# A change to a kernel

A Trainium2 kernel in raw Bass. Each change is traced through the code before it is run; then its result is given, and at the end why.

## The inputs

From the reference program:

~~~python
D_MODEL = 1024
BATCH = 1
SEQ = 256
DEPTH = 4
N_MIXERS = 3
EPS = 1e-6
N_NORMS = 6
D_FF = 2816
CONV_W = 3
ATT_HEADS = 16
ATT_HD = 64
DILATION_PAIRS = ((128, 1), (512, 4), (2048, 16))
N_GROUPS = len(DILATION_PAIRS)
ATT_BLOCK = 128
ROPE_THETA = 500000.0
ROT_DIM = ATT_HD // 4
ML_HEADS = 4
ML_DQK = 128
ML_DV = D_MODEL // ML_HEADS
ML_CHUNK = 64
ML_PROJ = 2 * ML_HEADS * ML_DQK + 2 * ML_HEADS * ML_DV + 2 * ML_HEADS
N_CONV_LAYERS = (DEPTH + 2) // 3
N_ATTN_LAYERS = (DEPTH + 1) // 3
N_MLSTM_LAYERS = DEPTH // 3
kernel_name = "hybrid_conv_dilattn_mlstm_macaron"
_drawn_inputs = setup_inputs
def setup_inputs(seed: int = 0) -> dict:
    key = jax.random.key(seed)
    ks = jax.random.split(key, 18)
    D = D_MODEL
    def w(k, shape, fan_in):
        return jax.random.normal(k, shape, jnp.float32) * fan_in ** -0.5
    return {
        "x": jax.random.normal(ks[0], (BATCH, SEQ, D), jnp.float32),
        "norm_g": 1.0 + 0.05 * jax.random.normal(ks[1], (DEPTH, N_NORMS, D), jnp.float32),
        "ffn1_wg": w(ks[2], (DEPTH, D, D_FF), D),
        "ffn1_wu": w(ks[3], (DEPTH, D, D_FF), D),
        "ffn1_wd": w(ks[4], (DEPTH, D_FF, D), D_FF),
        "ffn2_wg": w(ks[5], (DEPTH, D, D_FF), D),
        "ffn2_wu": w(ks[6], (DEPTH, D, D_FF), D),
        "ffn2_wd": w(ks[7], (DEPTH, D_FF, D), D_FF),
        "conv_w_in": w(ks[8], (N_CONV_LAYERS, D, 3 * D), D),
        "conv_k": w(ks[9], (N_CONV_LAYERS, CONV_W, D), CONV_W),
        "conv_w_out": w(ks[10], (N_CONV_LAYERS, D, D), D),
        "attn_w_in": w(ks[11], (N_ATTN_LAYERS, D, N_GROUPS * 3 * ATT_HEADS * ATT_HD), D),
        "attn_w_out": w(ks[12], (N_ATTN_LAYERS, ATT_HEADS * ATT_HD, D), ATT_HEADS * ATT_HD),
        "mlstm_w_in": w(ks[13], (N_MLSTM_LAYERS, D, ML_PROJ), D),
        "mlstm_b_i": 0.01 * jax.random.normal(ks[14], (N_MLSTM_LAYERS, ML_HEADS), jnp.float32),
        "mlstm_b_f": jnp.linspace(3.0, 6.0, ML_HEADS, dtype=jnp.float32)[None, :]
                     + 0.01 * jax.random.normal(ks[15], (N_MLSTM_LAYERS, ML_HEADS), jnp.float32),
        "mlstm_w_out": w(ks[16], (N_MLSTM_LAYERS, ML_HEADS * ML_DV, D), ML_HEADS * ML_DV),
    }
def setup_inputs(seed=0):
    import zlib
    import numpy as np
    out = dict(_drawn_inputs(seed))
    spreads = {}
    factors = {'mlstm_b_i': 56.402}
    for name, (base, spread) in spreads.items():
        noise = np.random.default_rng([zlib.crc32(name.encode()), seed]).standard_normal(out[name].shape)
        drawn = base * np.exp(spread * noise) if base else spread * noise
        out[name] = __import__('jax').numpy.asarray(drawn.astype(out[name].dtype))
    for name, factor in factors.items():
        out[name] = (out[name] * factor).astype(out[name].dtype)
    return out
~~~

## The kernel

This version passes the check below. Parts that the changes do not touch are left out, as marked.

~~~python
from contextlib import ExitStack
import concourse.bass as bass
from concourse import mybir
F32 = mybir.dt.float32
F32R = mybir.dt.float32r
ALU = mybir.AluOpType
ACT = mybir.ActivationFunctionType
P = 128
D = 1024
SEQ = 256
TILES = SEQ // P
DEPTH = 4
D_FF = 2816
EPS = 1e-6
KD = D // P
CHUNK = 256
CHUNKS = D_FF // CHUNK
FT = CHUNK // P
BLOCKS = D_FF // P
EARLY = 4
PIECE = 2048
RAW = 3
RING = 6
CONV_W = 3
CONV_STEPS = D // 256
GROUPS = ((128, 1), (512, 4), (2048, 16))
NG = len(GROUPS)
HD = 64
ROT = HD // 4
QUARTERS = 4
QH = 4
QP = 3 * NG
# ... lines 33 to 35 left out
NEG = -1e30
MASK_LOW = -3e38
# ... lines 38 to 41 left out
ATT_PIECES = QUARTERS * QP + OUT_PIECES
ML_PIECES = 12 + OUT_PIECES
LAYER_KINDS = ("conv", "att", "ml", "conv")
KINDS = [k for mixer in LAYER_KINDS for k in ("ffn", mixer, "ffn")]
COUNT = {"ffn": FFN_PIECES, "conv": CONV_PIECES, "att": ATT_PIECES, "ml": ML_PIECES}
# ... lines 47 to 55 stand in the diff
def block_piece(i):
    return {4: 4, 5: 6}.get(i, i + i // 2 - 1) if i < BLOCKS - 2 else 3 * CHUNKS - 5 + i - (BLOCKS - 2)
def down_piece(c):
    return {0: 5, CHUNKS - 3: 3 * CHUNKS - 3, CHUNKS - 2: 3 * CHUNKS - 2, CHUNKS - 1: 3 * CHUNKS - 1}.get(c, 3 * c + 4)
def build(nc, x_in, gains, stream, gate_w, gate_b, conv_k, ident_in, rope_in, att_mask_in, ml_mask_in,
          tri_in, out):
    with ExitStack() as ctx:
        def sb(name, shape, dt=F32):
            return ctx.enter_context(nc.sbuf_tensor(name, shape, dt))
        def sem(name):
            return ctx.enter_context(nc.semaphore(name))
        ps = ctx.enter_context(nc.psum_tensor("ps", [P, 8, 512], F32))
# ... lines 68 to 81 left out
        ident = sb("ident", [P, P])
        region = sb("region", [P, REGION])
        used = [0]
        def from_region(shape, dt=F32):
            n = 1
            for s in shape:
                n *= s
            a = region[:, used[0]:used[0] + n]
            used[0] += n
            assert used[0] <= REGION, used[0]
            if dt is not F32:
                a = a.bitcast(dt)
            if len(shape) == 2:
                a = a.rearrange("p (a b) -> p a b", a=shape[0])
            if len(shape) == 3:
                a = a.rearrange("p (a b c) -> p a b c", a=shape[0], b=shape[1])
            return a
        conv_kT = sb("conv_kT", [P, 2, CONV_W, KD])
        rope = sb("rope", [P, TILES, 2, QH * ROT])
        att_mask = sb("att_mask", [P, NG, 2 * P])
# ... lines 102 to 108 left out
        oT_hi = sb("oT_hi", [P, KD, SEQ], F32R)
        oT_lo = sb("oT_lo", [P, KD, SEQ], F32R)
# ... lines 111 to 118 left out
        piece_used = sem("piece_used")
# ... lines 120 to 138 left out
        hT_split = sem("hT_split")
        oT_high_done = sem("oT_high_done")
        oT_split = sem("oT_split")
# ... lines 142 to 147 stand in the diff
        proj_copied = sem("proj_copied")
        rope_products = sem("rope_products")
        rope_done = sem("rope_done")
        qkT_in_psum = sem("qkT_in_psum")
        qkT_done = sem("qkT_done")
        scores_ready = sem("scores_ready")
        masked = sem("masked")
        max_ready = sem("max_ready")
        exp_done = sem("exp_done")
        recip_done = sem("recip_done")
        probs_ready = sem("probs_ready")
        pT_in_psum = sem("pT_in_psum")
        pT_done = sem("pT_done")
        o_ready = sem("o_ready")
# ... lines 162 to 185 left out
        stored = sem("stored")
        CONSTS = 16 * 7
        used[0] = 0
# ... lines 189 to 194 stand in the diff
        qk = from_region([2, TILES * QH * HD]).rearrange("p a (t c) -> p a t c", t=TILES)
        rope_c, rope_s = ([from_region([QH, ROT]) for _ in range(TILES)] for _ in range(2))
        qT = from_region([NG, 2, SEQ])
        kT = from_region([NG, 2, SEQ])
        v = from_region([NG, TILES, QH * HD])
        probs = [from_region([NG, 3 * P]) for _ in range(2)]
        smax = from_region([2, 2])
        nmax = from_region([2, 2])
        den = from_region([2, 2])
        rden = from_region([2, 2])
# ... lines 205 to 235 left out
        def conv_no(sub):
            return KINDS[:sub].count("conv")
        OT = {"ffn": 0, "conv": CONV_STEPS, "att": 2 * QUARTERS, "ml": NH}
        def ot_before(sub):
            return sum(OT[k] for k in KINDS[:sub])
        def early(i):
            return i % 2, i // 2
        H_SPLITS = EARLY // 2 + BLOCKS - EARLY
# ... lines 244 to 283 left out
        def _(pe):
# ... lines 285 to 288 left out
            def weights_ready(p):
                pe.wait_ge(piece_split, p + 1)
# ... lines 291 to 303 left out
            def ffn(sub):
# ... lines 305 to 389 left out
                for t in range(TILES):
                    for c in range(CHUNKS - 3, CHUNKS):
                        if t == 0:
                            pe.wait_ge(hT_split, s0 + splits_up_to(FT * c + 1))
                        down(c, w0 + down_piece(c), t)
            def project_out(sub):
                p0 = w_of(sub + 1) - OUT_PIECES
                pe.wait_ge(oT_split, ot_before(sub + 1))
                for t in range(TILES):
                    tok = slice(t * P, (t + 1) * P)
                    for q in range(OUT_PIECES):
                        slot = (p0 + q) % RING
                        weights_ready(p0 + q)
                        for k4 in range(4):
                            k, cols = 4 * (q % 2) + k4, slice(k4 * 512, (k4 + 1) * 512)
                            last = products(ps[:, Y_BANK + 2 * t + q // 2, :], oT_hi[:, k, tok], oT_lo[:, k, tok],
                                            w_high[:, slot, cols], w_low[:, slot, cols], k == 0, k == KD - 1)
                        if t == 1:
                            last.then_inc(piece_used, 1)
                    if t == 0:
                        last.then_inc(y_ready, 1)
            def features_first(slot, bank):
                for j in range(2):
                    for k in range(KD):
                        cols = slice(k * 256 + j * P, k * 256 + (j + 1) * P)
                        last = products(ps[:, bank, j * SEQ:(j + 1) * SEQ], w_high[:, slot, cols],
                                        w_low[:, slot, cols], xT_high[:, k, :], xT_low[:, k, :],
                                        k == 0, k == KD - 1)
                return last
            def tokens_first(slot, acc, t):
                for k in range(KD):
                    tok, cols = slice(t * P, (t + 1) * P), slice(k * 256, (k + 1) * 256)
                    last = products(acc, xT_high[:, k, tok], xT_low[:, k, tok], w_high[:, slot, cols],
                                    w_low[:, slot, cols], k == 0, k == KD - 1)
                return last
            def conv(sub):
                w0 = w_of(sub)
# ... lines 427 to 509 stand in the diff
                for t in range(TILES):
                    transpose_x(sub, t)
                    x_ready(sub, t)
# ... lines 513 to 520 left out
                def feature_piece(i):
                    weights_ready(w0 + i)
                    features_first((w0 + i) % RING, i % 4).then_inc(piece_used, 1)
                def token_piece(i):
# ... lines 525 to 528 left out
                    last.then_inc(piece_used, 1)
                def scores(n):
                    if n >= 2:
                        pe.wait_ge(a_ready, n - 1)
                    nc.tensor.matmul(ps[:, 6 + n % 2, 0:P], mqT[:, n, 0:P], mkT[:, n, 0:P], start=True, stop=True)
                    nc.tensor.matmul(ps[:, 6 + n % 2, P:3 * P], mqT[:, n, P:2 * P], mkT[:, n, :], start=True,
                                     stop=True).then_inc(ml_scores, 1)
# ... lines 536 to 596 left out
        def _(act):
            act.dma_start(ident[:, :], ident_in).then_inc(ident_landed, 16)
            act.dma_start(gain[:, 1, :], gains[0].partition_broadcast(P)).then_inc(gain_landed, 16)
            def high(p, turn=0):
                if p >= PIECES:
                    return
                act.wait_ge(raw_landed[p % RAW], 16 * (p // RAW + 1) + 32 * turn)
                if p >= RING:
                    act.wait_ge(piece_used, p - RING + 1 + RING * turn)
                nc.scalar.activation(w_high[:, p % RING, :], raw[:, p % RAW, :], ACT.Copy).then_inc(piece_high, 1)
# ... lines 607 to 674 left out
            def ffn(sub):
# ... lines 676 to 706 left out
                for i in range(BLOCKS - 4, BLOCKS):
                    silu_of(sub, i)
                    if i < BLOCKS - 1:
                        high(w0 + block_piece(i) + 5)
                    h_high(sub, i)
                high(w0 + FFN_PIECES + 1)
# ... lines 713 to 775 stand in the diff
                nc.scalar.activation(gw_high[:, :, :], gw_raw[:, :, :], ACT.Copy).then_inc(gw_high_done, 1)
                act.wait_ge(gate_step, 3)
                nc.scalar.activation(exp_f, neg_abs, ACT.Exp).then_inc(gate_exp, 1)
                act.wait_ge(gate_exp, 1)
                nc.scalar.activation(ln_f, exp_f, ACT.Ln, bias=1.0).then_inc(gate_ln, 1)
                def copy_out(i):
                    act.wait_ge(piece_used, w0 + i + 1)
                    if i < 4:
                        to = (mqT if i < 2 else mkT)[:, 2 * (i % 2):2 * (i % 2) + 2, :].rearrange("p a b -> p (a b)")
                        nc.scalar.activation(to, ps[:, i % 4, :], ACT.Copy, scale=1.0 if i < 2 else DQK ** -0.5)\
                          .then_inc(ml_copied, 1)
                    elif i < 8:
                        nc.scalar.activation(mv[:, i - 4, :, :].rearrange("p a b -> p (a b)"), ps[:, i % 4, :],
                                             ACT.Copy).then_inc(ml_copied, 1)
                    else:
                        nc.scalar.activation(mog[:, i - 8, :, :].rearrange("p a b -> p (a b)"), ps[:, i % 4, :],
                                             ACT.Sigmoid).then_inc(ml_copied, 1)
                def decay_of(n):
# ... lines 794 to 796 left out
                    if n == 0:
                        act.wait_ge(ml_floor_sum, 1)
                        nc.scalar.activation(floor_e, floor_in, ACT.Exp).then_inc(ml_floor, 1)
                    nc.scalar.activation(decay[:, n % 2, 0:P], masked_row(n, 0), ACT.Exp, bias=neg_m[:, n, 0:1])
                    nc.scalar.activation(decay[:, n % 2, P:3 * P], masked_row(n, 1), ACT.Exp,
                                         bias=neg_m[:, n, 1:2]).then_inc(decay_ready, 1)
                def copy_aT(n):
                    act.wait_ge(aT_in_psum, n + 1)
                    nc.scalar.activation(aT[:, n, :], ps[:, 4 + n % 2, 0:3 * P], ACT.Copy).then_inc(aT_done, 1)
                def o_high(n):
                    act.wait_ge(mhT_in_psum, n + 1)
                    nc.scalar.activation(oT_hi[:, 2 * n:2 * n + 2, :].rearrange("p a b -> p (a b)"), ps[:, 4 + n % 2, :],
                                         ACT.Copy).then_inc(oT_high_done, 1)
# ... lines 810 to 838 left out
        def _(dve):
            nc.vector.memset(minus_half[:, :], -0.5).then_inc(consts_set, 1)
            nc.vector.memset(ones[:, :], 1.0).then_inc(consts_set, 1)
            def low(p, turn=0):
                if p >= PIECES:
                    return
                dve.wait_ge(piece_high, p + 1 + RING * turn)
                nc.vector.tensor_tensor(w_low[:, p % RING, :], raw[:, p % RAW, :], w_high[:, p % RING, :],
                                        ALU.subtract).then_inc(piece_split, 1)
# ... lines 848 to 912 left out
            def ffn(sub):
# ... lines 914 to 949 left out
                low(w0 + FFN_PIECES + 1)
                low(w0 + FFN_PIECES + 2)
            def conv(sub):
                w0, layer = w_of(sub), conv_no(sub)
                n0, o0 = CONV_STEPS * layer, ot_before(sub)
# ... lines 955 to 968 stand in the diff
                        for e in range(2):
                            k = conv_kT[:, layer, j, 2 * s + e:2 * s + e + 1]
                            shifted = cu[:, e, CONV_W - 1 - j:CONV_W - 1 - j + SEQ]
                            if j == 0:
                                tap = nc.vector.tensor_scalar(z[:, e, :], shifted, k, None, ALU.mult)
                            else:
                                dve.wait_ge(tap_done, taps + 2 * (j - 1) + e + 1)
# ... lines 976 to 987 stand in the diff
                                            ALU.subtract).then_inc(oT_split, 1)
                low(p + 7)
# ... lines 990 to 1047 stand in the diff
                dve.wait_ge(gw_high_done, 1)
                nc.vector.tensor_tensor(gw_low[:, :, :], gw_raw[:, :, :], gw_high[:, :, :], ALU.subtract).then_inc(gw_split, 1)
                dve.wait_ge(gates_in_psum, 1)
                for t in range(TILES):
# ... lines 1052 to 1056 left out
                nc.vector.tensor_scalar(neg_f, forget, -1.0, None, ALU.mult).then_inc(gate_step, 1)
# ... lines 1058 to 1060 left out
                nc.vector.scalar_tensor_tensor(out=lf, in0=forget, scalar=0.0, in1=ln_f, op0=ALU.min,
                                               op1=ALU.subtract).then_inc(lf_ready, 1)
# ... lines 1063 to 1067 left out
                nc.vector.tensor_tensor(r_col, gates[:, :, 0:NH], cum, ALU.subtract).then_inc(gate_step, 1)
# ... lines 1069 to 1087 left out
                nc.vector.tensor_scalar(neg_m, rmax, 0.0, -1.0, ALU.max, ALU.mult).then_inc(ml_max_ready, 1)
# ... lines 1089 to 1121 left out
                def o_low(n):
                    dve.wait_ge(oT_high_done, o0 + n + 1)
                    nc.vector.tensor_tensor(oT_lo[:, 2 * n:2 * n + 2, :].rearrange("p a b -> p (a b)"),
                                            ps[:, 4 + n % 2, :], oT_hi[:, 2 * n:2 * n + 2, :].rearrange("p a b -> p (a b)"),
                                            ALU.subtract).then_inc(oT_split, 1)
# ... lines 1127 to 1145 left out
        def _(pool):
            pool.wait_ge(consts_set, 1)
            steps = [0]
            def rstd(to, mean, n, arrived, value, done):
                pool.wait_ge(arrived, value)
                nc.gpsimd.tensor_scalar(mean_eps[:, n:n + 1], mean, EPS, None, ALU.add).then_inc(eps_added, 1)
                steps[0] += 1
                pool.wait_ge(eps_added, steps[0])
                nc.gpsimd.tensor_tensor(to, mean_eps[:, n:n + 1], minus_half[:, :], ALU.pow).then_inc(done, 1)
# ... lines 1155 to 1164 left out
def lay_out(inputs):
    import numpy as np
    w = {k: np.asarray(v) for k, v in inputs.items()}
    stream = np.empty((PIECES, P, PIECE), np.float32)
    def columns(m, c, n):
        return m[:, c:c + n].reshape(KD, P, n).transpose(1, 0, 2)
# ... lines 1171 to 1174 left out
    for sub, kind in enumerate(KINDS):
        p, n = BASE[sub], done[kind]
        done[kind] += 1
        if kind == "ffn":
# ... lines 1179 to 1187 left out
            for c in range(CHUNKS):
                stream[p + down_piece(c)] = wd[c * CHUNK:(c + 1) * CHUNK].reshape(FT, P, D).transpose(1, 0, 2).reshape(P, PIECE)
        elif kind == "conv":
            for s in range(CONV_STEPS):
                for part, third in enumerate((1, 2, 0)):
                    stream[p + 3 * s + part] = columns(w["conv_w_in"][n], third * D + 256 * s, 256).reshape(P, PIECE)
# ... lines 1194 to 1201 stand in the diff
                stream[p + i] = columns(w["mlstm_w_in"][n], 256 * i, 256).reshape(P, PIECE)
            put_out(p + 12, w["mlstm_w_out"][n])
    gate_w = np.ascontiguousarray(columns(w["mlstm_w_in"][0], 12 * 256, 2 * NH))
# ... lines 1205 to 1209 left out
    rope = np.ascontiguousarray(tables.reshape(TILES, P, 2, QH * ROT).transpose(1, 0, 2, 3))
    q, k = np.arange(P)[:, None], np.arange(P)[None, :]
    att_mask = np.full((P, NG, 2 * P), NEG, np.float32)
# ... lines 1213 to 1233 left out
~~~

## The check

Each version is built for the chip and then run in the instruction-level simulator with its race detector on. The run must end, and the outputs must be finite and agree with the reference within bounds. A version can fail by a data race, a semaphore race, a deadlock, NaN or inf, wrong values, a read of memory that it has not written, or a refusal by the build. The simulator fills memory that was never written with NaN and refuses most reads of bytes that still belong to an earlier tile. The race detector takes semaphore waits and drains, with what follows from them, as order. Queue order serves between TensorE's matmuls and transposes, except in the row-tile case below; on another engine it does not order a compute instruction's write after an earlier compute instruction's read, whatever the distance. It also counts as data races, when nothing orders them, two engines on one PSUM bank and 32-partition quadrant, reads included; two matmuls from different row tiles of one tiling mode into one bank and quadrant; and two Pool instructions in which different Q7 cores both read or both write the same 16 partitions, the cores being counted from each operand's start partition. A wait on an engine's compute instruction covers its earlier compute instructions. Most reads of SBUF or PSUM bytes last written under another tensor's name are refused, padding included.

## Change 1, to the kernel above

~~~diff
--- before.py
+++ after.py
@@ -47,9 +47,11 @@
 BASE = [sum(COUNT[k] for k in KINDS[:n]) for n in range(len(KINDS) + 1)]
 PIECES = BASE[-1]
 SUBLAYERS = len(KINDS)
+QK = 2 * NG
 GU_BANK = 0
 T_BANK = 2
 Y_BANK = 4
+O_BANK = (1, 0)
 CONV_BANKS = ((4, 5, 0), (1, 6, 7))
 def early_piece(c):
     return 2 * c
@@ -142,6 +144,10 @@
         c_copied = sem("c_copied")
         pads_zeroed = sem("pads_zeroed")
         cu_ready = sem("cu_ready")
+        conv_tile0 = sem("conv_tile0")
+        token_copied = sem("token_copied")
+        token_cu_ready = sem("token_cu_ready")
+        step0_in_psum = sem("step0_in_psum")
         tap_done = sem("tap_done")
         conv_ready = sem("conv_ready")
         proj_ready = sem("proj_ready")
@@ -189,6 +195,7 @@
         c_sb = from_region([2, SEQ])
         cu = from_region([2, SEQ + 2])
         z = from_region([2, SEQ])
+        c_tok, cu_tok, b_tok = (from_region([TILES, 256]) for _ in range(3))
         used[0] = 0
         pT = from_region([NG, 3 * P])
         used[0] = 0
@@ -427,83 +434,115 @@
                 for t in range(TILES):
                     transpose_x(sub, t)
                     x_ready(sub, t)
-                for s in range(CONV_STEPS):
+                    for part in range(3):
+                        weights_ready(w0 + part)
+                        last = tokens_first((w0 + part) % RING, ps[:, CONV_BANKS[t][part], 0:256], t)
+                        last.then_inc(conv_tile0 if t == 0 else piece_used, 1)
+                for s in range(1, CONV_STEPS):
                     for part in range(3):
                         p = w0 + 3 * s + part
+                        if p == w0 + 3:
+                            pe.wait_ge(token_copied, 4 * conv_no(sub) + 1)
                         weights_ready(p)
-                        features_first(p % RING, CONV_BANKS[s % 2][part]).then_inc(piece_used, 1)
+                        features_first(p % RING, CONV_BANKS[(s + 1) % 2][part]).then_inc(piece_used, 1)
+                        if p == w0 + 3:
+                            pe.wait_ge(token_copied, 4 * conv_no(sub) + 4)
+                            pe.wait_ge(token_cu_ready, 2 * conv_no(sub) + 2)
+                            for e, rows in enumerate((cu_tok, b_tok)):
+                                for j in range(2):
+                                    for t in range(TILES):
+                                        last = nc.tensor.transpose(ps[:, T_BANK + e, j * SEQ + t * P:j * SEQ + (t + 1) * P],
+                                                                   rows[:, t, j * P:(j + 1) * P], ident[:, :])
+                            last.then_inc(step0_in_psum, 1)
                 project_out(sub)
             def attention(sub):
                 w0 = w_of(sub)
                 for t in range(TILES):
                     transpose_x(sub, t)
                     x_ready(sub, t)
-                def project(quarter, qs, turn):
-                    def transpose_qk(i, t):
-                        n = 2 * (i // 3 * 2 + i % 3) + t
-                        pe.wait_ge(rope_done, 4 * NG * quarter + n + 1)
-                        if n >= 2:
-                            pe.wait_ge(qkT_done, 4 * NG * quarter + n - 1)
-                        for j in range(2):
-                            last = nc.tensor.transpose(ps[:, 4 + t, j * P:(j + 1) * P], qk[:, i % 2, t, j * P:(j + 1) * P],
-                                                       ident[:, :])
-                        last.then_inc(qkT_in_psum, 1)
-                    for i in range(QP):
-                        p = w0 + QP * qs + i
-                        weights_ready(p + 3 * RING * turn)
-                        for t in range(TILES):
-                            if i >= 2:
-                                pe.wait_ge(proj_copied, 2 * QP * quarter + 2 * (i - 2) + t + 1)
-                            last = tokens_first(p % RING, ps[:, (2 * i + t) % 4, 0:256], t)
-                            last.then_inc(proj_ready if t == 0 else piece_used, 1)
-                            if i % 3:
-                                transpose_qk(i - 1, t)
-                def attend(quarter, qs):
-                    def scores(hh):
-                        rows, j = slice(hh % 2 * HD, hh % 2 * HD + HD), hh // 2
-                        if hh >= 1:
-                            pe.wait_ge(masked, QH * quarter + hh)
-                        for g in range(NG):
-                            nc.tensor.matmul(ps[:, g // 2, g % 2 * 256:g % 2 * 256 + 256], qT[rows, g, j, P:2 * P],
-                                             kT[rows, g, j, :], start=True, stop=True)
-                            last = nc.tensor.matmul(ps[:, 2, g * P:(g + 1) * P], qT[rows, g, j, 0:P],
-                                                    kT[rows, g, j, 0:P], start=True, stop=True)
-                        last.then_inc(scores_ready, 1)
-                    def transpose_probs(hh):
-                        pe.wait_ge(probs_ready, QH * quarter + hh + 1)
-                        for g in range(NG):
-                            for n in range(3):
-                                last = nc.tensor.transpose(ps[:, 3 + g, n * P:(n + 1) * P],
-                                                           probs[hh % 2][:, g, n * P:(n + 1) * P], ident[:, :])
-                        last.then_inc(pT_in_psum, 1)
-                    def times_v(hh):
-                        pe.wait_ge(pT_done, QH * quarter + hh + 1)
-                        cols = slice(hh * HD, (hh + 1) * HD)
-                        rows = slice(hh % 2 * HD, hh % 2 * HD + HD)
-                        bank = 6 + hh // 2
-                        if hh % 2 == 0:
-                            pe.wait_ge(oT_split, ot_before(sub) + 2 * quarter)
-                        for g in range(NG):
-                            nc.tensor.matmul(ps[rows, bank, 0:SEQ], v[:, g, 0, cols], pT[:, g, 0:2 * P],
-                                             start=g == 0, stop=False, skip_group_check=True)
-                            last = nc.tensor.matmul(ps[rows, bank, P:SEQ], v[:, g, 1, cols], pT[:, g, 2 * P:3 * P],
-                                                    start=False, stop=g == NG - 1, skip_group_check=True)
-                        if hh % 2:
-                            last.then_inc(o_ready, 1)
-                    pe.wait_ge(proj_copied, 2 * QP * (quarter + 1))
-                    pe.wait_ge(qkT_done, 4 * NG * (quarter + 1))
-                    scores(0)
-                    for hh in range(QH):
-                        if hh + 1 < QH:
-                            scores(hh + 1)
-                        if hh:
-                            times_v(hh - 1)
-                        transpose_probs(hh)
-                    times_v(QH - 1)
                 with pe.Fori(0, QUARTERS // 2) as turn:
                     for qs in range(2):
-                        project(2 * turn + qs, qs, turn)
-                        attend(2 * turn + qs, qs)
+                        quarter = 2 * turn + qs
+                        head0, part0 = QH * quarter, NG * QH * quarter
+                        def project(i, t):
+                            m, p = 2 * i + t, w0 + QP * qs + i
+                            weights_ready(p + 3 * RING * turn)
+                            if i >= QK:
+                                bank = ((0, 1), (7, 0), (1, 0))[i - QK][t]
+                                if i == QK:
+                                    pe.wait_ge(oT_split, ot_before(sub) + 2 * quarter)
+                                else:
+                                    pe.wait_ge(proj_copied, 2 * QP * quarter + (m - 2 if m < 2 * QP - 1 else m - 1))
+                            else:
+                                bank = 2 + m % 3
+                                if m >= 3:
+                                    pe.wait_ge(proj_copied, 2 * QP * quarter + m - 2)
+                            last = tokens_first(p % RING, ps[:, bank, 0:256], t)
+                            last.then_inc(proj_ready if t == 0 else piece_used, 1)
+                        def transpose_qk(m):
+                            pe.wait_ge(rope_done, 2 * QK * quarter + m + 1)
+                            if m >= 2:
+                                pe.wait_ge(qkT_done, 2 * QK * quarter + m - 1)
+                            for j in range(2):
+                                last = nc.tensor.transpose(ps[:, 5 + m % 2, j * P:(j + 1) * P],
+                                                           qk[:, m // 2 % 2, m % 2, j * P:(j + 1) * P], ident[:, :])
+                            last.then_inc(qkT_in_psum, 1)
+                        def scores(hh):
+                            rows, j = slice(hh % 2 * HD, hh % 2 * HD + HD), hh // 2
+                            if hh == 0:
+                                pe.wait_ge(proj_copied, 2 * QP * quarter + 2 * QK)
+                                pe.wait_ge(qkT_done, 2 * QK * (quarter + 1))
+                            else:
+                                pe.wait_ge(masked, head0 + hh)
+                            for g in range(NG):
+                                nc.tensor.matmul(ps[:, 2 + g // 2, g % 2 * 256:g % 2 * 256 + 256], qT[rows, g, j, P:2 * P],
+                                                 kT[rows, g, j, :], start=True, stop=True)
+                                last = nc.tensor.matmul(ps[:, 4, g * P:(g + 1) * P], qT[rows, g, j, 0:P],
+                                                        kT[rows, g, j, 0:P], start=True, stop=True)
+                            last.then_inc(scores_ready, 1)
+                        def transpose_probs(hh):
+                            pe.wait_ge(probs_ready, head0 + hh + 1)
+                            if hh == 0:
+                                pe.wait_ge(proj_copied, 2 * QP * quarter + 2 * QK + 3)
+                            for g in range(NG):
+                                for n in range(3):
+                                    last = nc.tensor.transpose(ps[:, 5 + g, n * P:(n + 1) * P],
+                                                               probs[hh % 2][:, g, n * P:(n + 1) * P], ident[:, :])
+                                last.then_inc(pT_in_psum, 1)
+                        def times_v(hh):
+                            cols = slice(hh * HD, (hh + 1) * HD)
+                            rows = slice(hh % 2 * HD, hh % 2 * HD + HD)
+                            if hh == 0:
+                                pe.wait_ge(proj_copied, 2 * QP * (quarter + 1))
+                            for g in range(NG):
+                                pe.wait_ge(pT_done, part0 + NG * hh + g + 1)
+                                nc.tensor.matmul(ps[rows, O_BANK[hh // 2], 0:SEQ], v[:, g, 0, cols], pT[:, g, 0:2 * P],
+                                                 start=g == 0, stop=False, skip_group_check=True)
+                                last = nc.tensor.matmul(ps[rows, O_BANK[hh // 2], P:SEQ], v[:, g, 1, cols],
+                                                        pT[:, g, 2 * P:3 * P], start=False, stop=g == NG - 1,
+                                                        skip_group_check=True)
+                            if hh % 2:
+                                last.then_inc(o_ready, 1)
+                        for m in range(2 * QK + 2):
+                            project(m // 2, m % 2)
+                            if 1 <= m <= 2 * QK:
+                                transpose_qk(m - 1)
+                        scores(0)
+                        project(QK + 1, 0)
+                        project(QK + 1, 1)
+                        scores(1)
+                        transpose_probs(0)
+                        project(QK + 2, 0)
+                        project(QK + 2, 1)
+                        scores(2)
+                        times_v(0)
+                        transpose_probs(1)
+                        scores(3)
+                        times_v(1)
+                        transpose_probs(2)
+                        times_v(2)
+                        transpose_probs(3)
+                        times_v(3)
                 project_out(sub)
             def mlstm(sub):
                 w0 = w_of(sub)
@@ -713,63 +752,96 @@
                 high(w0 + FFN_PIECES + 2)
             def conv(sub):
                 w0, n0 = w_of(sub), CONV_STEPS * conv_no(sub)
-                for s in range(CONV_STEPS):
+                def copy_token_rows(t, part, to):
+                    if t == 0:
+                        act.wait_ge(conv_tile0, 3 * conv_no(sub) + part + 1)
+                    else:
+                        act.wait_ge(piece_used, w0 + part + 1)
+                    nc.scalar.activation(to[:, t, :], ps[:, CONV_BANKS[t][part], 0:256], ACT.Copy).then_inc(token_copied, 1)
+                def o_high(s):
+                    act.wait_ge(conv_ready, n0 + s + 1)
+                    nc.scalar.activation(oT_hi[:, 2 * s:2 * s + 2, :], z, ACT.Copy).then_inc(oT_high_done, 1)
+                copy_token_rows(0, 0, c_tok)
+                copy_token_rows(0, 2, b_tok)
+                high(w0 + 5)
+                copy_token_rows(1, 0, c_tok)
+                high(w0 + 6)
+                copy_token_rows(1, 2, b_tok)
+                high(w0 + 7)
+                for s in range(1, CONV_STEPS):
                     p = w0 + 3 * s
                     act.wait_ge(piece_used, p + 1)
-                    nc.scalar.activation(c_sb.rearrange("p a b -> p (a b)"), ps[:, CONV_BANKS[s % 2][0], :],
+                    if s >= 2:
+                        act.wait_ge(cu_ready, n0 + s)
+                    nc.scalar.activation(c_sb.rearrange("p a b -> p (a b)"), ps[:, CONV_BANKS[(s + 1) % 2][0], :],
                                          ACT.Copy).then_inc(c_copied, 1)
                     high(p + 5)
                     high(p + 6)
+                    if s == 1:
+                        o_high(0)
                     high(p + 7)
-                    act.wait_ge(conv_ready, n0 + s + 1)
-                    nc.scalar.activation(oT_hi[:, 2 * s:2 * s + 2, :], z, ACT.Copy).then_inc(oT_high_done, 1)
+                    o_high(s)
             def attention(sub):
                 w0 = w_of(sub)
-                def project(quarter, qs, turn):
-                    def copy_out(i, t):
-                        p = w0 + QP * qs + i
-                        if t == 0:
-                            act.wait_ge(proj_ready, QP * quarter + i + 1)
-                        else:
-                            act.wait_ge(piece_used, p + 1 + 3 * RING * turn)
-                        to = v[:, i // 3, t, :] if i % 3 == 2 else qk[:, i % 2, t, :]
-                        nc.scalar.activation(to, ps[:, (2 * i + t) % 4, 0:256], ACT.Copy).then_inc(proj_copied, 1)
-                    def copy_qkT(i, t):
-                        act.wait_ge(qkT_in_psum, 4 * NG * quarter + 2 * (i // 3 * 2 + i % 3) + t + 1)
-                        to = (kT if i % 3 else qT)[:, i // 3, :, t * P:(t + 1) * P]
-                        nc.scalar.activation(to, ps[:, 4 + t, 0:2 * P].rearrange("p (j c) -> p j c", j=2),
-                                             ACT.Copy).then_inc(qkT_done, 1)
-                    for i in range(QP):
-                        for t in range(TILES):
-                            copy_out(i, t)
-                            if i % 3:
-                                copy_qkT(i - 1, t)
-                        high(w0 + QP * qs + i + 5, 3 * turn)
-                def attend(quarter, qs):
-                    def exp(hh):
-                        pr = probs[hh % 2]
-                        act.wait_ge(max_ready, QH * quarter + hh + 1)
-                        for t, cols in ((1, slice(P, 3 * P)), (0, slice(0, P))):
-                            last = nc.scalar.activation(pr[:, :, cols], pr[:, :, cols], ACT.Exp, scale=HD ** -0.5,
-                                                        bias=nmax[:, hh % 2, t:t + 1], accum_out=den[:, hh % 2, t:t + 1])
-                        last.then_inc(exp_done, 1)
-                    exp(0)
-                    for hh in range(QH):
-                        act.wait_ge(pT_in_psum, QH * quarter + hh + 1)
-                        nc.scalar.activation(pT, ps[:, 3:6, 0:3 * P], ACT.Copy).then_inc(pT_done, 1)
-                        if hh + 1 < QH:
-                            exp(hh + 1)
-                        if hh % 2 == 0 and hh:
-                            o_high(quarter, qs, hh // 2 - 1)
-                    o_high(quarter, qs, QH // 2 - 1)
-                def o_high(quarter, qs, j):
-                    act.wait_ge(o_ready, 2 * quarter + j + 1)
-                    nc.scalar.activation(oT_hi[:, bass.ds(2 * quarter + j, 1), :].rearrange("p a b -> p (a b)"),
-                                         ps[:, 6 + j, 0:SEQ], ACT.Copy).then_inc(oT_high_done, 1)
                 with act.Fori(0, QUARTERS // 2) as turn:
                     for qs in range(2):
-                        project(2 * turn + qs, qs, turn)
-                        attend(2 * turn + qs, qs)
+                        quarter = 2 * turn + qs
+                        head0, part0 = QH * quarter, NG * QH * quarter
+                        def copy_out(i, t):
+                            if t == 0:
+                                act.wait_ge(proj_ready, QP * quarter + i + 1)
+                            else:
+                                act.wait_ge(piece_used, w0 + QP * qs + i + 1 + 3 * RING * turn)
+                            if i >= QK:
+                                to, bank = v[:, i - QK, t, :], ((0, 1), (7, 0), (1, 0))[i - QK][t]
+                            else:
+                                to, bank = qk[:, i % 2, t, :], 2 + (2 * i + t) % 3
+                            nc.scalar.activation(to, ps[:, bank, 0:256], ACT.Copy).then_inc(proj_copied, 1)
+                        def copy_qkT(m):
+                            act.wait_ge(qkT_in_psum, 2 * QK * quarter + m + 1)
+                            to = (kT if m // 2 % 2 else qT)[:, m // 4, :, m % 2 * P:(m % 2 + 1) * P]
+                            nc.scalar.activation(to, ps[:, 5 + m % 2, 0:2 * P].rearrange("p (j c) -> p j c", j=2),
+                                                 ACT.Copy).then_inc(qkT_done, 1)
+                        def piece(i):
+                            high(w0 + QP * qs + i + 5, 3 * turn)
+                        def exp(hh):
+                            pr = probs[hh % 2]
+                            act.wait_ge(max_ready, head0 + hh + 1)
+                            for t, cols in ((1, slice(P, 3 * P)), (0, slice(0, P))):
+                                last = nc.scalar.activation(pr[:, :, cols], pr[:, :, cols], ACT.Exp, scale=HD ** -0.5,
+                                                            bias=nmax[:, hh % 2, t:t + 1],
+                                                            accum_out=den[:, hh % 2, t:t + 1])
+                            last.then_inc(exp_done, 1)
+                        def copy_pT(hh):
+                            for g in range(NG):
+                                act.wait_ge(pT_in_psum, part0 + NG * hh + g + 1)
+                                nc.scalar.activation(pT[:, g, :], ps[:, 5 + g, 0:3 * P], ACT.Copy).then_inc(pT_done, 1)
+                        def o_high(j):
+                            act.wait_ge(o_ready, 2 * quarter + j + 1)
+                            nc.scalar.activation(oT_hi[:, bass.ds(2 * quarter + j, 1), :].rearrange("p a b -> p (a b)"),
+                                                 ps[:, O_BANK[j], 0:SEQ], ACT.Copy).then_inc(oT_high_done, 1)
+                        for i in range(QK + 1):
+                            for t in range(TILES):
+                                copy_out(i, t)
+                                if 1 <= 2 * i + t <= 2 * QK:
+                                    copy_qkT(2 * i + t - 1)
+                            piece(i)
+                        exp(0)
+                        copy_out(QK + 1, 0)
+                        piece(QK + 1)
+                        copy_out(QK + 1, 1)
+                        exp(1)
+                        copy_pT(0)
+                        piece(QK + 2)
+                        copy_out(QK + 2, 0)
+                        copy_out(QK + 2, 1)
+                        exp(2)
+                        copy_pT(1)
+                        exp(3)
+                        copy_pT(2)
+                        o_high(0)
+                        copy_pT(3)
+                        o_high(1)
             def mlstm(sub):
                 w0 = w_of(sub)
                 act.wait_ge(loaded, CONSTS)
@@ -955,14 +1027,30 @@
                 dve.wait_ge(loaded, CONSTS)
                 nc.vector.memset(cu[:, :, 0:2], 0.0).then_inc(pads_zeroed, 1)
                 dve.wait_ge(pads_zeroed, layer + 1)
+                for t in range(TILES):
+                    dve.wait_ge(token_copied, 4 * layer + 2 * t + 1)
+                    if t == 0:
+                        dve.wait_ge(conv_tile0, 3 * layer + 2)
+                    else:
+                        dve.wait_ge(piece_used, w0 + 2)
+                    nc.vector.tensor_tensor(cu_tok[:, t, :], c_tok[:, t, :], ps[:, CONV_BANKS[t][1], 0:256],
+                                            ALU.mult).then_inc(token_cu_ready, 1)
+                    low(w0 + 5 + t)
+                low(w0 + 7)
                 for s in range(CONV_STEPS):
-                    p, n, banks = w0 + 3 * s, n0 + s, CONV_BANKS[s % 2]
-                    low(p + 5)
-                    dve.wait_ge(c_copied, n + 1)
-                    dve.wait_ge(piece_used, p + 2)
-                    nc.vector.tensor_tensor(cu[:, :, 2:SEQ + 2], c_sb,
-                                            ps[:, banks[1], :].rearrange("p (j c) -> p j c", j=2),
-                                            ALU.mult).then_inc(cu_ready, 1)
+                    p, n, banks = w0 + 3 * s, n0 + s, CONV_BANKS[(s + 1) % 2]
+                    b = ps[:, banks[2] if s else T_BANK + 1, :].rearrange("p (j c) -> p j c", j=2)
+                    if s == 0:
+                        dve.wait_ge(step0_in_psum, layer + 1)
+                        nc.vector.tensor_copy(cu[:, :, 2:SEQ + 2], ps[:, T_BANK, :].rearrange("p (j c) -> p j c", j=2))\
+                            .then_inc(cu_ready, 1)
+                    else:
+                        low(p + 5)
+                        dve.wait_ge(c_copied, (CONV_STEPS - 1) * layer + s)
+                        dve.wait_ge(piece_used, p + 2)
+                        nc.vector.tensor_tensor(cu[:, :, 2:SEQ + 2], c_sb,
+                                                ps[:, banks[1], :].rearrange("p (j c) -> p j c", j=2),
+                                                ALU.mult).then_inc(cu_ready, 1)
                     dve.wait_ge(cu_ready, n + 1)
                     taps = 2 * CONV_W * n
                     for j in range(CONV_W):
@@ -976,12 +1064,12 @@
                                 tap = nc.vector.scalar_tensor_tensor(out=z[:, e, :], in0=shifted, scalar=k,
                                                                      in1=z[:, e, :], op0=ALU.mult, op1=ALU.add)
                             tap.then_inc(tap_done, 1)
-                    low(p + 6)
-                    dve.wait_ge(piece_used, p + 3)
+                    if s:
+                        low(p + 6)
+                        dve.wait_ge(piece_used, p + 3)
                     dve.wait_ge(tap_done, taps + 2 * CONV_W)
-                    nc.vector.tensor_tensor(z, z, ps[:, banks[2], :].rearrange("p (j c) -> p j c", j=2),
-                                            ALU.mult).then_inc(conv_ready, 1)
-                    if s + 1 < CONV_STEPS:
+                    nc.vector.tensor_tensor(z, z, b, ALU.mult).then_inc(conv_ready, 1)
+                    if 0 < s < CONV_STEPS - 1:
                         low(p + 7)
                     dve.wait_ge(oT_high_done, o0 + s + 1)
                     nc.vector.tensor_tensor(oT_lo[:, 2 * s:2 * s + 2, :], z, oT_hi[:, 2 * s:2 * s + 2, :],
@@ -990,58 +1078,67 @@
             def attention(sub):
                 w0, o0 = w_of(sub), ot_before(sub)
                 dve.wait_ge(loaded, CONSTS)
-                def rotate(quarter, i, t):
-                    n = 2 * (i // 3 * 2 + i % 3) + t
-                    dve.wait_ge(proj_copied, 2 * QP * quarter + 2 * i + t + 1)
-                    q = qk[:, i % 2, t, :].rearrange("p (h c) -> p h c", h=QH)
-                    cos, sin = (rope[:, t, e, :].rearrange("p (h c) -> p h c", h=QH) for e in range(2))
-                    by_cos, by_sin = rope_c[t], rope_s[t]
-                    if n >= 2:
-                        dve.wait_ge(rope_done, 4 * NG * quarter + n - 1)
-                    nc.vector.tensor_tensor(by_cos, q[:, :, 0:ROT], cos, ALU.mult)
-                    nc.vector.tensor_tensor(by_sin, q[:, :, 0:ROT], sin, ALU.mult).then_inc(rope_products, 1)
-                    dve.wait_ge(rope_products, 4 * NG * quarter + n + 1)
-                    half = ROT // 2
-                    nc.vector.tensor_tensor(q[:, :, 0:half], by_cos[:, :, 0:half], by_sin[:, :, half:ROT], ALU.subtract)
-                    nc.vector.tensor_tensor(q[:, :, half:ROT], by_cos[:, :, half:ROT], by_sin[:, :, 0:half],
-                                            ALU.add).then_inc(rope_done, 1)
-                def attend(quarter, qs):
-                    for hh in range(QH):
-                        n, pr = QH * quarter + hh, probs[hh % 2]
-                        dve.wait_ge(scores_ready, n + 1)
-                        nc.vector.memset(den[:, hh % 2, :], 0.0)
-                        s1 = ps[:, 0:2, :].rearrange("p a b -> p (a b)")[:, 0:NG * 2 * P].rearrange("p (g c) -> p g c", g=NG)
-                        nc.vector.tensor_tensor_reduce(pr[:, :, P:3 * P], s1, att_mask[:, :, :], 1.0, MASK_LOW, ALU.add,
-                                                       ALU.max, smax[:, hh % 2, 1:2])
-                        s0 = ps[:, 2, 0:NG * P].rearrange("p (g c) -> p g c", g=NG)
-                        nc.vector.tensor_tensor_reduce(pr[:, :, 0:P], s0, att_mask[:, :, P:2 * P], 1.0, MASK_LOW,
-                                                       ALU.add, ALU.max, smax[:, hh % 2, 0:1]).then_inc(masked, 1)
-                        dve.wait_ge(masked, n + 1)
-                        nc.vector.tensor_scalar(nmax[:, hh % 2, :], smax[:, hh % 2, :], -HD ** -0.5, None,
-                                                ALU.mult).then_inc(max_ready, 1)
-                        dve.wait_ge(exp_done, n + 1)
-                        nc.vector.reciprocal(rden[:, hh % 2, :], den[:, hh % 2, :]).then_inc(recip_done, 1)
-                        dve.wait_ge(recip_done, n + 1)
-                        nc.vector.tensor_scalar(pr[:, :, 0:P], pr[:, :, 0:P], rden[:, hh % 2, 0:1], None, ALU.mult)
-                        nc.vector.tensor_scalar(pr[:, :, P:3 * P], pr[:, :, P:3 * P], rden[:, hh % 2, 1:2], None,
-                                                ALU.mult).then_inc(probs_ready, 1)
-                    for j in range(QH // 2):
-                        o_low(quarter, j)
-                def o_low(quarter, j):
-                    dve.wait_ge(oT_high_done, o0 + 2 * quarter + j + 1)
-                    at = bass.ds(2 * quarter + j, 1)
-                    nc.vector.tensor_tensor(oT_lo[:, at, :].rearrange("p a b -> p (a b)"), ps[:, 6 + j, 0:SEQ],
-                                            oT_hi[:, at, :].rearrange("p a b -> p (a b)"),
-                                            ALU.subtract).then_inc(oT_split, 1)
                 with dve.Fori(0, QUARTERS // 2) as turn:
                     for qs in range(2):
                         quarter = 2 * turn + qs
+                        head0 = QH * quarter
+                        def rotate(i, t):
+                            n = 2 * i + t
+                            dve.wait_ge(proj_copied, 2 * QP * quarter + n + 1)
+                            q = qk[:, i % 2, t, :].rearrange("p (h c) -> p h c", h=QH)
+                            cos, sin = (rope[:, t, e, :].rearrange("p (h c) -> p h c", h=QH) for e in range(2))
+                            by_cos, by_sin = rope_c[t], rope_s[t]
+                            if n >= 2:
+                                dve.wait_ge(rope_done, 2 * QK * quarter + n - 1)
+                            nc.vector.tensor_tensor(by_cos, q[:, :, 0:ROT], cos, ALU.mult)
+                            nc.vector.tensor_tensor(by_sin, q[:, :, 0:ROT], sin, ALU.mult).then_inc(rope_products, 1)
+                            dve.wait_ge(rope_products, 2 * QK * quarter + n + 1)
+                            half = ROT // 2
+                            nc.vector.tensor_tensor(q[:, :, 0:half], by_cos[:, :, 0:half], by_sin[:, :, half:ROT],
+                                                    ALU.subtract)
+                            nc.vector.tensor_tensor(q[:, :, half:ROT], by_cos[:, :, half:ROT], by_sin[:, :, 0:half],
+                                                    ALU.add).then_inc(rope_done, 1)
+                        def mask(hh):
+                            n, pr = head0 + hh, probs[hh % 2]
+                            dve.wait_ge(scores_ready, n + 1)
+                            nc.vector.memset(den[:, hh % 2, :], 0.0)
+                            s1 = ps[:, 2:4, :].rearrange("p a b -> p (a b)")[:, 0:NG * 2 * P]
+                            nc.vector.tensor_tensor_reduce(pr[:, :, P:3 * P], s1.rearrange("p (g c) -> p g c", g=NG),
+                                                           att_mask[:, :, :], 1.0, MASK_LOW, ALU.add, ALU.max,
+                                                           smax[:, hh % 2, 1:2])
+                            s0 = ps[:, 4, 0:NG * P].rearrange("p (g c) -> p g c", g=NG)
+                            nc.vector.tensor_tensor_reduce(pr[:, :, 0:P], s0, att_mask[:, :, P:2 * P], 1.0, MASK_LOW,
+                                                           ALU.add, ALU.max, smax[:, hh % 2, 0:1]).then_inc(masked, 1)
+                            dve.wait_ge(masked, n + 1)
+                            nc.vector.tensor_scalar(nmax[:, hh % 2, :], smax[:, hh % 2, :], -HD ** -0.5, None,
+                                                    ALU.mult).then_inc(max_ready, 1)
+                        def normalize(hh):
+                            n, pr = head0 + hh, probs[hh % 2]
+                            dve.wait_ge(exp_done, n + 1)
+                            nc.vector.reciprocal(rden[:, hh % 2, :], den[:, hh % 2, :]).then_inc(recip_done, 1)
+                            dve.wait_ge(recip_done, n + 1)
+                            nc.vector.tensor_scalar(pr[:, :, 0:P], pr[:, :, 0:P], rden[:, hh % 2, 0:1], None, ALU.mult)
+                            nc.vector.tensor_scalar(pr[:, :, P:3 * P], pr[:, :, P:3 * P], rden[:, hh % 2, 1:2], None,
+                                                    ALU.mult).then_inc(probs_ready, 1)
+                        def o_low(j):
+                            dve.wait_ge(oT_high_done, o0 + 2 * quarter + j + 1)
+                            at = bass.ds(2 * quarter + j, 1)
+                            nc.vector.tensor_tensor(oT_lo[:, at, :].rearrange("p a b -> p (a b)"),
+                                                    ps[:, O_BANK[j], 0:SEQ],
+                                                    oT_hi[:, at, :].rearrange("p a b -> p (a b)"),
+                                                    ALU.subtract).then_inc(oT_split, 1)
                         for i in range(QP):
-                            if i % 3 < 2:
+                            if i < QK:
                                 for t in range(TILES):
-                                    rotate(quarter, i, t)
+                                    rotate(i, t)
                             low(w0 + QP * qs + i + 5, 3 * turn)
-                        attend(quarter, qs)
+                            if i >= QK:
+                                mask(i - QK)
+                                normalize(i - QK)
+                        mask(3)
+                        normalize(3)
+                        for j in range(QH // 2):
+                            o_low(j)
             def mlstm(sub):
                 w0, o0 = w_of(sub), ot_before(sub)
                 dve.wait_ge(loaded, CONSTS)
@@ -1194,8 +1291,8 @@
             put_out(p + 3 * CONV_STEPS, w["conv_w_out"][n])
         elif kind == "att":
             for quarter in range(QUARTERS):
-                for i in range(QP):
-                    stream[p + QP * quarter + i] = columns(w["attn_w_in"][n], i * D + 256 * quarter, 256).reshape(P, PIECE)
+                for i, third in enumerate([3 * g + e for g in range(NG) for e in range(2)] + [3 * g + 2 for g in range(NG)]):
+                    stream[p + QP * quarter + i] = columns(w["attn_w_in"][n], third * D + 256 * quarter, 256).reshape(P, PIECE)
             put_out(p + QP * QUARTERS, w["attn_w_out"][n])
         else:
             for i in range(12):
~~~

### Trace

1. Hunks in order.
   - Constants: `QK = 2 * NG` = 6, `O_BANK = (1, 0)`.
   - Semaphores: `conv_tile0`, `token_copied`, `token_cu_ready`, `step0_in_psum`.
   - Region: `c_tok, cu_tok, b_tok` after `z`.
   - PE conv: step 0 runs token-first per tile in banks 4,5,0 / 1,6,7, then is transposed into banks 2,3; steps 1..3 use `CONV_BANKS[(s + 1) % 2]`.
   - PE attention: q/k projections in banks 2..4, qk transposes in 5,6, v in 0,1,7, scores in 2..4, probabilities in 5..7, output in 1,0.
   - ACT conv and attention follow the new orders; `pT` is copied per group.
   - DVE conv and attention: the same.
   - Host: attention pieces reordered.

2. Layout. `c_sb` 512, `cu` 516 and `z` 512 make 1540 floats; three times 512 brings 3076. The attention carve alone needs 1024 + 256 + 3072 + 1536 + 2304 + 16 = 8208, and the `REGION` assert admits that already. No bytes are added.

3. Host order. The list is q0,k0,q1,k1,q2,k2,v0,v1,v2. `copy_out` puts i<6 into `qk[:, i % 2, t, :]` and i≥6 into `v[:, i - QK, ...]`; `copy_qkT` picks kT for odd `m // 2` and group `m // 4`. For m=6, piece 3 is k1: kT, group 1. The indices agree.

4. Conv, token part. Could tile 0's products hit live y data? Banks 4,5 hold tile 0's y from the ffn; `transpose_x(sub, 0)` and `x_ready` precede, and the new x depends on that y having been read. Tile 1's y is in 6,7, and those banks are written only after `x_ready(sub, 1)`. Banks 0,1 were consumed before the final down products. The helpers' bodies are left out, but x rows cannot exist before these reads.
   Counts: tile 0 gives `conv_tile0` 3·layer+1..3, tile 1 gives `piece_used` w0+1..w0+3. ACT's copies run (0,c)=1, (0,b)=2, (1,c)=3, (1,b)=4. DVE waits 4·layer+1 and +3, with `conv_tile0` 3·layer+2 and `piece_used` w0+2 for part 1. These match.

5. Does PE overwrite unread banks at step 1? p=w0+3 writes bank 4 after `token_copied` +1. Then waits +4 and `token_cu_ready` +2 cover every token bank, so part 1 (bank 5), part 2 (bank 0) and step 2 (1,6,7) are free. Step 3 returns to 4,5,0. Its `weights_ready(w0+9)` needs `low(w0+9)`, which DVE issues in s=1 after `dve.wait_ge(c_copied, ...)`, so ACT's read of bank 4 is before it. `low(w0+10)` follows step 1's cu product and z product, so banks 5 and 0 are released too: waiting on a DVE instruction covers its earlier ones.

6. Transposes to banks 2,3. `x_ready` for both tiles has passed, so the x copies out of those banks are done. Output columns j·256+t·128 receive `rows[:, t, j*P:(j+1)*P]` transposed: channel on partitions, token along the row, as `cu[:, :, 2:]` needs. DVE reads after `step0_in_psum` layer+1. `b` is bank 3 for s=0. Each DVE product has only one PSUM tensor, so the Trainium skill's PSUM rule against two is kept.

7. Conv stream and deadlock. `low` calls: 5,6,7 ahead; s=1 gives 8,9,10; s=2 gives 11,12,13; s=3 gives 14,15, with 16 after the loop. `high` calls: 5,6,7, then 8,9,10 and so on to 16. Same sequence.
   Risk: `o_high(0)` sits between `high(w0+9)` and `high(w0+10)`. It needs `conv_ready` from DVE s=0, which needs `low(w0+7)` and the transposes; `high(w0+7)` needs `piece_used` w0+2, met by tile 1. `high(w0+9)` needs `piece_used` w0+4, given by PE before the transposes. DVE s=0 then waits for `oT_high_done` o0+1, delivered by `o_high(0)`. No cycle appears. s=1 continues: `low(w0+10)` waits on the high right after `o_high(0)`.

8. Conv reuse. `c_sb` at s=2 waits `cu_ready` n0+2, which is step 1's product. `c_copied` is 3·layer+s. `cu` at s=1 follows the `tap_done` wait of s=0. `z`'s first tap at s follows `cu_ready` n+1, and that instruction is later than the previous oT_lo read. All ordered.

9. Attention, q/k part. Project m writes bank 2+m%3; m=3 waits count 1, m=11 waits count 9, that is copy m−3. m=0..2 in the next quarter: banks 2..4 were last read by mask(3), covered by `probs_ready` in `transpose_probs(3)`. The qk slot for m was last transposed at m−4, before project m on PE, and ACT's copy waits for project m. Transposes in 5+m%2 wait `qkT_done` m−1; at m=0,1 the last readers were `copy_pT(3)`, waited in `times_v(3)`.

10. v banks. m=12,13 in banks 0,1 wait `oT_split` of the previous quarter's two `o_low`. m=14 in bank 7 waits 12, after the old `copy_pT(3)` on ACT. m=15 in bank 0 waits 13 = copy 12. m=16 in bank 1 waits 14 = copy 13. m=17 in bank 0 needs copy 15, count 16; the formula's special case gives m−1 = 16. Closed.

11. Attention heads. `scores(0)` waits 12 copies and all `qkT_done`; later heads wait `masked`, which also separates the two row tiles of 64 in banks 2..4. `transpose_probs(0)` waits count 15, so bank 7 has been copied; heads 1..3 follow `times_v(hh-1)`, whose `pT_done` waits cover banks 5..7. `times_v(0)` waits all 18 copies, so banks 1 and 0 and all of v are ready. Heads 2,3 go to bank 0 while `o_high(0)` reads bank 1. In one bank, heads use partition halves 0–63 and 64–127, and the skill scopes the accumulate-bit clearing to the quadrants written, so `start` on one half leaves the other.

12. `pT` overlaps `qk` and the rope scratch. Is qk still live when `copy_pT(0)` writes? `pT_in_psum` comes from PE after all twelve qk transposes, and those waited `rope_done`. In reverse, the next `copy_out(0, 0)` waits a projection issued after `times_v(3)`. `pT` between heads: `pT_in_psum` for hh comes after `times_v(hh-1)`. `probs[hh % 2]`: scores(2) follows `transpose_probs(0)`, scores(3) follows `transpose_probs(1)`.

13. Small tiles. `den` memset for hh follows the `recip_done` wait of hh−2; smax, nmax and rden reuse is covered by `exp_done` and `scores_ready`/`masked` waits. Group count: 12·quarter+3·hh+g+1 on both sides.

14. Deadlock walk, quarter 0. ACT `piece(6)` needs `piece_used` w0+6. exp(0) needs mask(0), after DVE `low(w0+11)`. PE: scores(0), project 7, scores(1) with masked 1. ACT copies 14, `high(w0+12)`, copies 15, exp(1); DVE `low(w0+12)`, mask(1), normalize(1). PE `transpose_probs(0)`, project 8 with count 16, scores(2). ACT `copy_pT(0)`, `high(w0+13)`, copies 16,17, exp(2); DVE `low(w0+13)`, mask(2). PE `times_v(0)`, `transpose_probs(1)`, scores(3). ACT `copy_pT(1)`, exp(3), `copy_pT(2)`, `o_high(0)`; PE supplies each. The next quarter starts with nothing owed; 18 pieces per turn keep the ring slots.

15. Weighing. No failure was found. The riskiest access is step 3's write of bank 4 after ACT's copy, with no direct wait; it closes through `weights_ready(p)` and DVE's `c_copied` wait. Second is bank 0 for m=17, closed by `m - 1`. Residual doubt lies in the left-out helpers. A pass is forecast.

Verdict before the run: it passes the check (chance of passing: 85 in 100).

### Result

The version passed the check.

## Why change 1 passed

A near version failed with a data race:

~~~text
PsumBankConflict: PSUM bank conflict (core 0): PE WRITE(ps) and the earlier Activation READ(ps) both use PSUM bank 0, partitions 0-31, and nothing orders them: the earlier instruction is Activation instruction #345 and engine PE is only synchronized with Activation instructions through #343.
Prior Instruction I-11725 : ACT Activation wait:S[piece_used]>=R[Activation_tmp_11722] out=[dt.float32@region_set+5120:[[8900, 128], [1, 256]]] in=[dt.float32@ps_set:[[4096, 128], [1, 256]], 0, 1, 0] func=ActivationFunctionType.Copy  update:S[proj_copied]++1
[cut]
~~~

From that version to this one:

~~~diff
--- before.py
+++ after.py
@@ -473,5 +473,5 @@
                                     pe.wait_ge(oT_split, ot_before(sub) + 2 * quarter)
                                 else:
-                                    pe.wait_ge(proj_copied, 2 * QP * quarter + m - 2)
+                                    pe.wait_ge(proj_copied, 2 * QP * quarter + (m - 2 if m < 2 * QP - 1 else m - 1))
                             else:
                                 bank = 2 + m % 3
~~~

The tightest place is the v projection, whose six accumulations share banks 0, 1 and 7 through `((0, 1), (7, 0), (1, 0))`. In order, m = 12 to 17 use banks 0, 1, 7, 0, 1, 0. For m = 15 and m = 16 the previous user of the bank is three steps back, so a count of `m - 2` includes its copy. For m = 17 it is m = 15, two steps back, so the count must be 16, which `m - 1` gives.

The near version waited for 15, which covers copies only through m = 14. Its message names a PE write and an Activation read on bank 0. The read's output, `region_set+5120`, is `v[:, 1, 1, :]`: v starts at 4352, plus 512 plus 256. That is the copy of m = 15. PE was synchronized through #343. By the code's order `copy_out(QK + 1, 0)`, `piece(QK + 1)`, `copy_out(QK + 1, 1)`, #343 is likely the copy of m = 14 and #345 that of m = 15.

The rule is in the message and in the PSUM page: two engines on one bank and quadrant need an order. The page says such an overlap raises an error on the chip, reads included; the near version on a chip is not run.

The trace in hindsight. Step 10 decided it: it listed each v bank and found that m=17 "needs copy 15, count 16; the formula's special case gives m−1 = 16". That is exactly the line the near version lacked. Step 15 put that access second and step 3's write of bank 4 first; both closures hold in the printed code.

Steps 4 and 6 rested on left-out lines, the bodies of `transpose_x` and `x_ready`. The pass settles that doubt for the simulator's run, and the deadlock walk of steps 7 and 14 with it.

To carry over. When accumulations on TensorE rotate through PSUM banks by an irregular table, compute for each one the last user of its bank and check that the wait count includes that user's copy, since a fixed distance can fail for one entry.
